# Startup RMS norm of x: the second token tile's sum of squares, its normalisation, and the semaphores around them

A Trainium2 kernel in raw Bass, reviewed for correctness before it was run.

## The reference

~~~python
import math
import jax, jax.numpy as jnp
from jax import lax
import numpy as np
D_MODEL = 2048
BATCH = 1
SEQ = 256
DEPTH = 1
CHUNK = 64
HEAD_DIM = 128
SWA_Q_HEADS = 8
SWA_KV_HEADS = 2
WINDOW = 128
WINDOW_CHUNKS = WINDOW // CHUNK
SB_HEADS = 8
SB_BLOCK = 128
DN_HEADS = 8
DN_CONV = 4
SWA_Q_W = SWA_Q_HEADS * HEAD_DIM
SWA_KV_W = SWA_KV_HEADS * HEAD_DIM
SB_W = SB_HEADS * HEAD_DIM
DN_W = DN_HEADS * HEAD_DIM
IN_WIDTHS = (SWA_Q_W, SWA_KV_W, SWA_KV_W,
             SB_W, SB_W, SB_W,
             3 * DN_W, DN_HEADS, DN_HEADS, DN_W,
             D_MODEL, D_MODEL, D_MODEL)
N_IN = sum(IN_WIDTHS)
N_GROUPS = 4
EXPERTS_PER_GROUP = 8
N_EXPERTS = N_GROUPS * EXPERTS_PER_GROUP
TOP_K = 2
D_EXPERT = 512
MOE_BLOCK = 128
PLE_DIM = 256
kernel_name = "hybrid_swa_stickbreak_gdn_hiermoe"
def rms_norm(x, gain, eps=1e-6):
    xf = x.astype(jnp.float32)
    y = xf * lax.rsqrt(jnp.mean(xf * xf, axis=-1, keepdims=True) + eps)
    return (y * gain.astype(jnp.float32)).astype(x.dtype)
def l2_norm(x, eps=1e-6):
    return x * lax.rsqrt(jnp.sum(x * x, axis=-1, keepdims=True) + eps)
def sliding_window_sink_attention(q, k, v, q_gain, k_gain, sinks):
    B, S, Hq, d = q.shape
    Hkv = k.shape[2]
    G = Hq // Hkv
    nC = S // CHUNK
    q = rms_norm(q, q_gain).astype(jnp.float32)
    k = rms_norm(k, k_gain).astype(jnp.float32)
    v = v.astype(jnp.float32)
    qc = q.reshape(B, nC, CHUNK, Hkv, G, d)
    kc = k.reshape(B, nC, CHUNK, Hkv, d)
    vc = v.reshape(B, nC, CHUNK, Hkv, d)
    def band(t):
        parts = [jnp.pad(t, ((0, 0), (j, 0), (0, 0), (0, 0), (0, 0)))[:, :nC]
                 for j in range(WINDOW_CHUNKS - 1, -1, -1)]
        return jnp.concatenate(parts, axis=2)
    kb, vb = band(kc), band(vc)
    offs = jnp.repeat(jnp.arange(WINDOW_CHUNKS - 1, -1, -1), CHUNK)
    valid = (jnp.arange(nC)[:, None] - offs[None, :]) >= 0
    scores = jnp.einsum('bcqhgd,bckhd->bchgqk', qc, kb) * (d ** -0.5)
    scores = jnp.where(valid[None, :, None, None, None, :], scores, -jnp.inf)
    sink = sinks.astype(jnp.float32).reshape(Hkv, G)[None, None, :, :, None, None]
    m = jnp.maximum(jnp.max(scores, axis=-1, keepdims=True), sink)
    e = jnp.exp(scores - m)
    probs = e / (jnp.sum(e, axis=-1, keepdims=True) + jnp.exp(sink - m))
    out = jnp.einsum('bchgqk,bckhd->bcqhgd', probs, vb)
    return out.reshape(B, S, Hq * d)
def stick_breaking_attention(q, k, v, q_gain, k_gain):
    B, S, H, d = q.shape
    q = rms_norm(q, q_gain).astype(jnp.float32) * (d ** -0.5)
    k = rms_norm(k, k_gain).astype(jnp.float32)
    v = v.astype(jnp.float32)
    outs = []
    for start in range(0, S, SB_BLOCK):
        end = start + SB_BLOCK
        z = jnp.einsum('bqhd,bkhd->bhqk', q[:, start:end], k[:, :end])
        causal = jnp.arange(end)[None, :] < (start + jnp.arange(SB_BLOCK))[:, None]
        log_not = jnp.where(causal, jax.nn.log_sigmoid(-z), 0.0)
        between = lax.cumsum(log_not, axis=3, reverse=True) - log_not
        a = jnp.where(causal, jnp.exp(jax.nn.log_sigmoid(z) + between), 0.0)
        outs.append(jnp.einsum('bhqk,bkhd->bqhd', a, v[:, :end]))
    return jnp.concatenate(outs, axis=1).reshape(B, S, H * d)
def causal_depthwise_conv(x, w):
    K = w.shape[0]
    S = x.shape[1]
    xp = jnp.pad(x, ((0, 0), (K - 1, 0), (0, 0)))
    y = xp[:, 0:S] * w[0]
    for j in range(1, K):
        y = y + xp[:, j:j + S] * w[j]
    return y
def gated_delta_net(q, k, v, a, b, z, a_log, dt_bias, out_gain):
    B, S, H, d = q.shape
    nC = S // CHUNK
    f32 = jnp.float32
    q = l2_norm(q.astype(f32)) * (d ** -0.5)
    k = l2_norm(k.astype(f32))
    v = v.astype(f32)
    beta = jax.nn.sigmoid(b.astype(f32))
    g = -jnp.exp(a_log.astype(f32)) * jax.nn.softplus(a.astype(f32) + dt_bias.astype(f32))
    def chunks(t):
        return t.reshape(B, nC, CHUNK, H, -1).transpose(0, 3, 1, 2, 4)
    qc, kc, vc = chunks(q), chunks(k), chunks(v)
    bc = chunks(beta[..., None])[..., 0]
    gc = lax.cumsum(chunks(g[..., None])[..., 0], axis=3)
    idx = jnp.arange(CHUNK)
    lower_incl = idx[:, None] >= idx[None, :]
    strict = idx[:, None] > idx[None, :]
    decay = jnp.exp(jnp.where(lower_incl, gc[..., :, None] - gc[..., None, :], -jnp.inf))
    kbeta = kc * bc[..., None]
    n_mat = -jnp.where(strict, jnp.einsum('bhncd,bhnkd->bhnck', kbeta, kc) * decay, 0.0)
    t_mat = jnp.eye(CHUNK, dtype=f32) + n_mat
    power = n_mat
    for _ in range(int(math.log2(CHUNK)) - 1):
        power = power @ power
        t_mat = t_mat + t_mat @ power
    u = t_mat @ (vc * bc[..., None])
    w = t_mat @ (kbeta * jnp.exp(gc)[..., None])
    attn_qk = jnp.where(lower_incl, jnp.einsum('bhncd,bhnkd->bhnck', qc, kc) * decay, 0.0)
    g_last = gc[..., -1]
    def step(state, xs):
        q_i, k_i, u_i, w_i, a_i, g_i, gl_i = xs
        v_new = u_i - w_i @ state
        o = (q_i * jnp.exp(g_i)[..., None]) @ state + a_i @ v_new
        state = (state * jnp.exp(gl_i)[..., None, None]
                 + jnp.einsum('bhck,bhcv->bhkv', k_i * jnp.exp(gl_i[..., None] - g_i)[..., None], v_new))
        return state, o
    xs = tuple(jnp.moveaxis(t, 2, 0) for t in (qc, kc, u, w, attn_qk, gc, g_last))
    state0 = jnp.zeros((B, H, d, d), f32)
    _, o = lax.scan(step, state0, xs)
    o = o.transpose(1, 0, 3, 2, 4).reshape(B, S, H, d)
    o = rms_norm(o, out_gain) * jax.nn.silu(z.astype(f32).reshape(B, S, H, d))
    return o.reshape(B, S, H * d)
def hierarchical_moe(h, w_group, b_group, w_router, b_router, w_gate, w_up, w_down):
    B, S, D = h.shape
    N = B * S
    hf = h.reshape(N, D)
    group_logits = (hf @ w_group).astype(jnp.float32) + b_group.astype(jnp.float32)
    group_probs = jax.nn.softmax(group_logits, axis=-1)
    group_idx = jnp.argmax(group_logits, axis=-1)
    group_p = jnp.take_along_axis(group_probs, group_idx[:, None], axis=1)[:, 0]
    exp_logits = ((hf @ w_router).astype(jnp.float32) + b_router.astype(jnp.float32)).reshape(
        N, N_GROUPS, EXPERTS_PER_GROUP)
    in_group = jnp.take_along_axis(exp_logits, group_idx[:, None, None], axis=1)[:, 0]
    top_vals, top_idx = lax.top_k(in_group, TOP_K)
    weights = jax.nn.softmax(top_vals, axis=-1) * group_p[:, None]
    expert_id = group_idx[:, None] * EXPERTS_PER_GROUP + top_idx
    M = N * TOP_K
    flat_e = expert_id.reshape(M)
    order = jnp.argsort(flat_e)
    sorted_e = flat_e[order]
    sorted_tok = order // TOP_K
    counts = jnp.bincount(flat_e, length=N_EXPERTS)
    padded = (counts + MOE_BLOCK - 1) // MOE_BLOCK * MOE_BLOCK
    pad_end = jnp.cumsum(padded)
    pad_start = pad_end - padded
    start = jnp.cumsum(counts) - counts
    dest = pad_start[sorted_e] + jnp.arange(M) - start[sorted_e]
    n_blocks = (M + N_EXPERTS * (MOE_BLOCK - 1) + MOE_BLOCK - 1) // MOE_BLOCK
    P = n_blocks * MOE_BLOCK
    buf_tok = jnp.zeros((P,), jnp.int32).at[dest].set(sorted_tok.astype(jnp.int32))
    x_buf = hf[buf_tok].reshape(n_blocks, MOE_BLOCK, D)
    block_e = jnp.minimum(jnp.searchsorted(pad_end, jnp.arange(n_blocks) * MOE_BLOCK, side='right'),
                          N_EXPERTS - 1)
    def expert_block(args):
        xb, e = args
        hid = jax.nn.silu(xb @ w_gate[e]) * (xb @ w_up[e])
        return hid @ w_down[e]
    y_buf = lax.map(expert_block, (x_buf, block_e)).reshape(P, D)
    y_sorted = y_buf[dest]
    w_sorted = weights.reshape(M)[order].astype(y_sorted.dtype)
    y = jax.ops.segment_sum(y_sorted * w_sorted[:, None], sorted_tok, num_segments=N)
    return y.reshape(B, S, D)
def setup_inputs(seed: int = 0) -> dict:
    key = jax.random.key(seed)
    ks = jax.random.split(key, 32)
    f32 = jnp.float32
    def normal(i, shape, fan_in):
        return jax.random.normal(ks[i], shape, f32) * (fan_in ** -0.5)
    def gain(i, shape):
        return 1.0 + 0.02 * jax.random.normal(ks[i], shape, f32)
    L = DEPTH
    return {
        "x": jax.random.normal(ks[0], (BATCH, SEQ, D_MODEL), f32),
        "p": jax.random.normal(ks[1], (DEPTH, BATCH, SEQ, PLE_DIM), f32),
        "mix_norm": gain(2, (L, D_MODEL)),
        "w_in": normal(3, (L, D_MODEL, N_IN), D_MODEL),
        "swa_q_norm": gain(4, (L, HEAD_DIM)),
        "swa_k_norm": gain(5, (L, HEAD_DIM)),
        "swa_sinks": 0.5 * jax.random.normal(ks[6], (L, SWA_Q_HEADS), f32),
        "sb_q_norm": gain(7, (L, HEAD_DIM)),
        "sb_k_norm": gain(8, (L, HEAD_DIM)),
        "dn_conv": normal(9, (L, DN_CONV, 3 * DN_W), DN_CONV),
        "dn_a_log": jnp.log(jax.random.uniform(ks[10], (L, DN_HEADS), f32, 1.0, 8.0)),
        "dn_dt_bias": 0.1 * jax.random.normal(ks[11], (L, DN_HEADS), f32),
        "dn_out_norm": gain(12, (L, HEAD_DIM)),
        "w_branch_a": normal(13, (L, SWA_Q_W, D_MODEL), SWA_Q_W),
        "w_branch_b": normal(14, (L, SB_W, D_MODEL), SB_W),
        "w_branch_c": normal(15, (L, DN_W, D_MODEL), DN_W),
        "w_out": normal(16, (L, D_MODEL, D_MODEL), D_MODEL),
        "ffn_norm": gain(17, (L, D_MODEL)),
        "w_group": normal(18, (L, D_MODEL, N_GROUPS), D_MODEL),
        "b_group": 0.01 * jax.random.normal(ks[19], (L, N_GROUPS), f32),
        "w_router": normal(20, (L, D_MODEL, N_EXPERTS), D_MODEL),
        "b_router": 0.01 * jax.random.normal(ks[21], (L, N_EXPERTS), f32),
        "w_e_gate": normal(22, (L, N_EXPERTS, D_MODEL, D_EXPERT), D_MODEL),
        "w_e_up": normal(23, (L, N_EXPERTS, D_MODEL, D_EXPERT), D_MODEL),
        "w_e_down": normal(24, (L, N_EXPERTS, D_EXPERT, D_MODEL), D_EXPERT),
        "ple_norm": gain(25, (L, D_MODEL)),
        "w_ple_gate": normal(26, (L, D_MODEL, D_MODEL), D_MODEL),
        "w_ple_proj": normal(27, (L, PLE_DIM, D_MODEL), PLE_DIM),
    }
def reference(x, p, mix_norm, w_in, swa_q_norm, swa_k_norm, swa_sinks, sb_q_norm, sb_k_norm,
              dn_conv, dn_a_log, dn_dt_bias, dn_out_norm, w_branch_a, w_branch_b, w_branch_c,
              w_out, ffn_norm, w_group, b_group, w_router, b_router, w_e_gate, w_e_up, w_e_down,
              ple_norm, w_ple_gate, w_ple_proj):
    B, S, _ = x.shape
    split_at = [int(c) for c in np.cumsum(IN_WIDTHS)[:-1]]
    for i in range(DEPTH):
        xn = rms_norm(x, mix_norm[i])
        proj = xn @ w_in[i]
        (aq, ak, av, bq, bk, bv, c_qkv, c_a, c_b, c_z, g_a, g_b, g_c) = jnp.split(proj, split_at, axis=-1)
        out_a = sliding_window_sink_attention(
            aq.reshape(B, S, SWA_Q_HEADS, HEAD_DIM), ak.reshape(B, S, SWA_KV_HEADS, HEAD_DIM),
            av.reshape(B, S, SWA_KV_HEADS, HEAD_DIM), swa_q_norm[i], swa_k_norm[i], swa_sinks[i])
        out_b = stick_breaking_attention(
            bq.reshape(B, S, SB_HEADS, HEAD_DIM), bk.reshape(B, S, SB_HEADS, HEAD_DIM),
            bv.reshape(B, S, SB_HEADS, HEAD_DIM), sb_q_norm[i], sb_k_norm[i])
        c_qkv = jax.nn.silu(causal_depthwise_conv(c_qkv, dn_conv[i]))
        cq, ck, cv = jnp.split(c_qkv, 3, axis=-1)
        out_c = gated_delta_net(
            cq.reshape(B, S, DN_HEADS, HEAD_DIM), ck.reshape(B, S, DN_HEADS, HEAD_DIM),
            cv.reshape(B, S, DN_HEADS, HEAD_DIM), c_a, c_b, c_z, dn_a_log[i], dn_dt_bias[i], dn_out_norm[i])
        merged = (jax.nn.sigmoid(g_a) * (out_a.astype(xn.dtype) @ w_branch_a[i])
                  + jax.nn.sigmoid(g_b) * (out_b.astype(xn.dtype) @ w_branch_b[i])
                  + jax.nn.sigmoid(g_c) * (out_c.astype(xn.dtype) @ w_branch_c[i]))
        x = x + merged @ w_out[i]
        x = x + hierarchical_moe(rms_norm(x, ffn_norm[i]), w_group[i], b_group[i], w_router[i],
                                 b_router[i], w_e_gate[i], w_e_up[i], w_e_down[i])
        ple_gate = jax.nn.sigmoid(rms_norm(x, ple_norm[i]) @ w_ple_gate[i])
        x = x + ple_gate * (p[i] @ w_ple_proj[i])
    return x
_drawn_inputs = setup_inputs
def setup_inputs(seed=0):
    import zlib
    import numpy as np
    out = dict(_drawn_inputs(seed))
    spreads = {}
    factors = {'swa_q_norm': 6.576,
     'swa_k_norm': 5.509,
     'swa_sinks': 8.0,
     'sb_q_norm': 19.036,
     'sb_k_norm': 10.722,
     'dn_dt_bias': 3.016,
     'dn_out_norm': 4.706,
     'b_group': 5.133,
     'b_router': 16.931,
     'ple_norm': 58.367,
     'ffn_norm': 2.801}
    for name, (base, spread) in spreads.items():
        noise = np.random.default_rng([zlib.crc32(name.encode()), seed]).standard_normal(out[name].shape)
        drawn = base * np.exp(spread * noise) if base else spread * noise
        out[name] = __import__('jax').numpy.asarray(drawn.astype(out[name].dtype))
    for name, factor in factors.items():
        out[name] = (out[name] * factor).astype(out[name].dtype)
    return out
~~~

## The kernel before

This version passed the check below.

Parts that the change does not touch are left out, as marked.

~~~python
import concourse.bass as bass
from concourse import mybir
from contextlib import ExitStack
F32 = mybir.dt.float32
F32R = mybir.dt.float32r
I32 = mybir.dt.int32
ALU = mybir.AluOpType
ACT = mybir.ActivationFunctionType
AX = mybir.AxisListType
ds = bass.ds
P = 128
D = 2048
KT = D // P
S = 256
TT = S // P
CH = 64
NCH = S // CH
NH = 8
SWQ, SWK, SWV = 0, 1024, 1280
SBQ, SBK, SBV = 1536, 2560, 3584
DNQ, DNK, DNV, DNAB, DNZ = 4608, 5632, 6656, 7680, 7696
GATE = 8720
N_IN = GATE + 3 * D
NE, NG, EPG = 32, 4, 8
DE = 512
WIN = 32
NSLOT = 2 * S
PLE = 256
HS = P ** -0.5
EPS = 1e-6
BIG = 1e30
F_NGC, F_BETA, F_BEG, F_KD, F_SINK, F_CONV = 0, 2, 4, 6, 8, 9
NF = 21
SMALL = 20
EXP_LN_SET = 6
PAIRS, PRO = 4, 4
NG_U, NU = 72, 88
def gate_units(i):
    return range(4) if i == 0 else range(6 * i - 2, 6 * i + 2)
def branch_units(i):
    return range(6 * i + 8, 6 * i + 10) if i < 11 else range(70, 72)
def out_units(n):
    return range(NG_U + 4 * n, NG_U + 4 * n + 4)
FIRST = 17
TRANSPOSE_AT = (26, 44, 62, 73)
PL_PIECE = (0, 1, 3, 4)
CHUNK_BANK = (0, 1, 2, 3, 4, 5, 0, 1)
ACC_BANK = (6, 4, 2, 0)
CHUNK_ORDER = (0, 1, 4, 5, 2, 3, 6, 7)
def hybrid_trunk(nc, x, p, mix_norm, w_in, swa_q_norm, swa_k_norm, swa_sinks, sb_q_norm, sb_k_norm, dn_conv,
                 dn_a_log, dn_dt_bias, dn_out_norm, w_branch_a, w_branch_b, w_branch_c, w_out, ffn_norm, w_group,
                 b_group, w_router, b_router, w_e_gate, w_e_up, w_e_down, ple_norm, w_ple_gate, w_ple_proj, out):
    ctx = ExitStack()
    with ctx:
        def sb(name, shape, dt=F32):
            return ctx.enter_context(nc.sbuf_tensor(name, shape, dt))
        sems = {}
        base = {name: (group, i) for group, names in (
            ("pool_step", ("iota", "ident", "consts")),
            ("pe_step", ("ksw_ss", "rows_bc", "abT", "vT", "ab_tok", "gc", "lT_mm", "logits", "pT_mm", "counts", "places", "slots")),
            ("act_step", ("x_rms0", "x_rms", "ksw_sq", "ksw_rt", "v_raw", "abT_sb", "vt_sw", "ab_sp", "gc_exp", "x1_rms", "gexps")),
            ("dve_step", ("eps", "rb", "kT_sw", "ab_v", "g", "gc_sb", "maxes", "chosen", "pT", "windows",
                          "jobs"))) for i, name in enumerate(names)}
        base.update(x3T_in=("xnT_in", 8))
        for b in range(PAIRS):
            base[f"ufull{b}"] = (f"full{b}", 16 * (1 + 2 * NH))
        base["u_hi"], base["u_lo"] = ("w_hi", PRO + 8 * NH), ("v_lo", 4 * NH + 2)
        for b in PL_PIECE:
            base[f"plfull{b}"] = (f"mfull{b}", 16 * (NE // 2 if b < 2 else NE))
        def sem(name):
            name = base.get(name, (name, 0))[0]
            if name not in sems:
                sems[name] = ctx.enter_context(nc.semaphore(name))
            return sems[name]
        def event(name, n):
            name, before = base.get(name, (name, 0))
            return sem(name), n + before
        ring_at = -(-nc.sbuf_base // 32) * 32
        ring = sb("ring", [P, 24576])
        x_tok_at = -(-nc.sbuf_base // 32) * 32
        x_tok = sb("x_tok", [P, TT, D])
        xnT_at = -(-nc.sbuf_base // 32) * 32
        xnT = sb("xnT", [P, KT, S])
        mo_at = -(-nc.sbuf_base // 32) * 32
        mo = sb("mo", [P, 10240])
        hp_at = -(-nc.sbuf_base // 32) * 32
        hp = sb("hp", [P, 4096])
        outs = mo[:, 4096:10240].rearrange("p (b h s) -> p b h s", b=3, h=NH)
        Gb = hp[:, 0:2048].rearrange("p (h s) -> p h s", h=NH)
        nBb = hp[:, 2048:4096].rearrange("p (h s) -> p h s", h=NH)
        slot = [ring[:, 2048 * s:2048 * s + 2048].rearrange("p (t n) -> p t n", t=KT) for s in range(8)]
        arenas = [[ring, 16384, 24576], [mo, 0, 4096]]
        def tmp(n):
            for a in arenas:
                if a[1] + n <= a[2]:
                    a[1] += n
                    return a[0][:, a[1] - n:a[1]]
            raise MemoryError(n)
        cv, ex = tmp(768), tmp(768)
        sq_sb, r_sb, qk_sb, qk_dn, vt_sw, sq_dn, r_dn = (tmp(512) for _ in range(7))
        am, smx = tmp(384), tmp(384)
        r_sw = tmp(256)
# ... lines 103 to 113 left out
        v_sb = v_sb.rearrange("p (t n) -> p t n", t=TT)
        vt_sw = vt_sw.rearrange("p (g n) -> p g n", g=2)
        raw_sb = sb("raw_sb", [P, 2, S])
        raw_dn = sb("raw_dn", [P, 3, 3 + S])
# ... lines 118 to 186 left out
        NPL = 8
# ... lines 188 to 191 left out
        bank = [ctx.enter_context(nc.psum_tensor(f"bank{i}", [P, 512], F32)) for i in range(8)]
        BLOCKS = (slice(0, CH), slice(CH, P))
# ... lines 194 to 213 left out
        def _(sp):
            for t in range(TT):
                sp.dma_start(x_tok[:, t, :], x.rearrange("a (t p) n -> p (a t) n", p=P)[:, t, :]).then_inc(sem(f"x_in{t}"), 16)
            sp.dma_start(ng[:], mix_norm.rearrange("a (t p) -> p (a t)", p=P)).then_inc(sem("ng_in"), 16)
            for s, c in enumerate((SWK, SWK + P, SWV, SWV + P)):
# ... lines 219 to 272 left out
            for u in range(NU):
                unit_load(u)
                if u == 74:
# ... lines 276 to 278 left out
                    sp.wait_ge(*event("unit_mm", gate_units(11)[3] + 1))
                    sp.dma_start(x_tok[:], x.rearrange("a (t p) n -> p (a t) n", p=P)).then_inc(sem("x_in"), 16)
                if u in (78, 80):
                    i = 4 + (u - 78) // 2
# ... lines 283 to 326 left out
        def _(pool):
# ... lines 328 to 334 left out
            pool.memset(masksw[:], 0.0)
            pool.drain()
            pool.tensor_copy(iota[:], ioi).then_inc(sem("iota"), 1)
            sel_(out=ident[:], in_=ident[:], compare_op=ALU.not_equal, fill=1.0, base=0, pattern=[[-1, P]],
# ... lines 339 to 347 left out
            sel_(out=sufc, in_=ones[:], compare_op=ALU.is_gt, fill=0.0, base=0, pattern=[[-1, P]], channel_multiplier=1)
            pool.drain()
            pool.memset(masksw[CH:P, 1, CH:P], -BIG)
            pool.drain()
            pool.memset(masksw[0:CH, 0, CH:P], -BIG)
            pool.memset(masksw[0:CH, 2, CH:P], -BIG)
            pool.drain()
            pool.memset(masksw[:, 1, 0:CH], -BIG)
            pool.tensor_scalar(desc[:, 0:NG], iota[:, 0:NG], -1.0, float(NG), ALU.mult, ALU.add)
            pool.tensor_scalar(desc[:, NG:NG + NE], iota[:, 0:NE], -1.0, float(NE), ALU.mult, ALU.add)
            pool.tensor_scalar(thr[:], iota[0:NE, 0:8], float(WIN), float(WIN), ALU.mult, ALU.add)
            pool.drain().then_inc(sem("consts"), 1)
            def lo(p, t):
                pool.wait_ge(*event("w_hi", t + 1))
                pool.tensor_tensor(wl[p][:], slot[p], wh[p][:], ALU.subtract).then_inc(sem("w_lo"), 1)
            for k in range(0, KT, 4):
                pool.wait_ge(*event("x_hi", k // 4 + 1))
                pool.tensor_tensor(xl[:, k:k + 4, 0:P], xnT[:, k:k + 4, 0:P], xh[:, k:k + 4, 0:P], ALU.subtract)\
                    .then_inc(sem("x_lo0"), 1)
            lo(1, 1)
            pool.wait_ge(*event("small_in", 16 * SMALL))
            pool.tensor_copy(abh[:], abw)
            pool.drain()
            pool.tensor_tensor(abl[:], abw, abh[:], ALU.subtract).then_inc(sem("ab_parts"), 1)
            def lo_pieces(p, t):
                pool.wait_ge(*event("w_hi", t + 1))
                for k in range(0, KT, 4):
                    i = pool.tensor_tensor(wl[p][:, k:k + 4, :], slot[p][:, k:k + 4, :], wh[p][:, k:k + 4, :], ALU.subtract)
                i.then_inc(sem("w_lo"), 1)
            for s in range(1, 8, 2):
                lo_pieces(s % PAIRS, s + PRO)
            with pool.Fori(1, NH) as h:
                for s in range(1, 8, 2):
                    lo_pieces(s % PAIRS, 8 * h + s + PRO)
            lo_pieces(1, 8 * NH + 1 + PRO)
            pool.wait_ge(*event("jobs", 1))
            pool.memset(swT, 0.0)
            pool.memset(ysb, 0.0)
            pool.drain().then_inc(sem("y"), 1)
        @block.tensor
        def _(pe):
            mm = pe.matmul
            pe.wait_ge(*event("ident", 1))
            def transposes(src, ready, evac, base):
                for i in range(8):
                    t, k = i // 4, 4 * (i % 4)
                    if i % 4 == 0:
                        pe.wait_ge(*event(ready, base // 4 + t + 1))
                    if i >= 4:
                        pe.wait_ge(*event(evac, base + i - 3))
                    for j in range(4):
                        m = pe.transpose(bank[2 + i % 4][:, j * P:j * P + P], src(t, k + j), ident[:])
                    m.then_inc(sem(evac + "_in"), 1)
            transposes(lambda t, k: x_n[:, t, k * P:k * P + P], "x_n", "xnT", 0)
            def tile(to, p, t, lo, part=0, parts=1, hold=None):
                steps = [(w_, x_, k) for w_, x_ in ((wh[p], xh), (wh[p], xl), (wl[p], xh)) for k in range(KT)]
                n = len(steps) // parts
                if part == 0:
                    pe.wait_ge(*event("w_hi", t + 1))
                for i in range(part * n, part * n + n):
                    w_, x_, k = steps[i]
                    if parts == 1 and i == KT:
                        pe.wait_ge(*event("x_lo0", 4))
                        pe.wait_ge(*event("x_lo1", 4))
                    if i == 2 * KT:
                        pe.wait_ge(*event(*lo))
                    if hold and i == part * n + n - 1:
                        hold()
                    m = mm(to, w_[:, k, :], x_[:, k, :], start=(i == 0), stop=(i == len(steps) - 1))
                return m
            pe.wait_ge(*event("x_hi", 8))
            for g in range(2):
                tile(bank[0][:, g * S:g * S + S], g, g, ("w_lo" if g else "v_lo", 1)).then_inc(sem("tile_mm"), 1)
            tile(bank[1][:, 0:S], 2, 2, ("v_lo", 2)).then_inc(sem("tile_mm"), 1)
            pe.wait_ge(*event("ksw_sq", 1))
            mm(bank[2][:], ones[:], sq_sb, start=True, stop=True).then_inc(sem("ksw_ss"), 1)
            tile(bank[1][:, S:2 * S], 3, 3, ("v_lo", 3)).then_inc(sem("tile_mm"), 1)
            pe.wait_ge(*event("small_in", 16 * SMALL))
            pe.wait_ge(*event("consts", 1))
            mm(bank[6][:, 0:60], ones[0:1, :], rows[0:1, 0:60], start=True, stop=True).then_inc(sem("rows_bc"), 1)
            pe.wait_ge(*event("ab_parts", 1))
            for i, (w_, x_) in enumerate(((abh, xh), (abh, xl), (abl, xh))):
                for k in range(KT):
                    m = mm(bank[7][0:16, 0:S], w_[:, k, :], x_[:, k, :], start=(i + k == 0), stop=(i == 2 and k == KT - 1))
            m.then_inc(sem("abT"), 1)
            pe.wait_ge(*event("v_raw", 1))
            for i in range(2 * TT):
                m = pe.transpose(bank[3][:, i * P:i * P + P], sq_dn[:, i * P:i * P + P], ident[:])
            m.then_inc(sem("vT"), 1)
            PIECES = ((0, 6), (6, 12), (12, 20), (20, 32))
            def wide(h, q, hold=None):
                s = q // 4
                p, to = s % PAIRS, bank[s % 2]
                if q % 4 == 0:
                    if not (isinstance(h, int) and 8 * h + s < 2):
                        pe.wait_ge(*event("raw", 8 * h + s - 1))
                    pe.wait_ge(*event("w_hi", 8 * h + s + PRO + 1))
                for i in range(*PIECES[q % 4]):
                    if i == KT:
                        pe.wait_ge(*(event("v_lo", 4 * h + s // 2 + 4) if s % 2 == 0 else event("w_lo", 4 * h + s // 2 + 2)))
                    if hold and i == PIECES[q % 4][1] - 1:
                        hold()
                    if i < KT:
# ... lines 451 to 583 left out
            wide(0, 0)
            pe.wait_ge(*event("abT_sb", 1))
            pe.wait_ge(*event("rb", 1))
            for t in range(TT):
# ... lines 588 to 603 left out
            with pe.Fori(1, NH) as h:
                mix(h - 1, h, lambda q, hold=None: wide(h, q, hold))
            def unit(u, to, hi, lo, k0, first, last, a=0, b=24, hold=None):
                p = u % PAIRS
                steps = [(x_, w_, t, k) for x_, w_ in ((hi, uh), (lo, uh), (hi, ul)) for t in range(TT) for k in range(4)]
# ... lines 609 to 622 left out
            tok = lambda t: slice(t * P, t * P + P)
            def gate_unit(i, j, a=0, b=24, hold=None):
                unit(gate_units(i)[j], bank[2 * (i % 2):2 * (i % 2) + 2], lambda k, t: xh[:, k, tok(t)],
                     lambda k, t: xl[:, k, tok(t)], 4 * j, j == 0, j == 3, a, b, hold)
            def first_gates(q, hold=None):
                if q == 0:
                    pe.wait_ge(*event("raw", 8 * NH))
# ... lines 630 to 716 left out
            O = rt[:, 6]
# ... lines 718 to 833 left out
            def ple_mm(u, t, product, ks=range(8), first=False, last=False):
                x_, w_ = ((x3h, plh[u % 2]), (x3l, plh[u % 2]), (x3h, pll[u % 4]))[product]
                for k in ks:
                    m = mm(bank[ACC_BANK[u // 2] + t][:], x_[:, 8 * (u % 2) + k, t * P:t * P + P], w_[:, k, :],
                           start=(first and k == 0), stop=(last and k == 7))
                return m
            pe.wait_ge(*event("y", w0 + more + 2))
# ... lines 841 to 847 left out
            for q in range(4):
# ... lines 849 to 853 left out
                for product in range(2):
                    for t in range(TT):
                        pe.wait_ge(*event(("x3_hi", "x3_lo")[product], CHUNK_ORDER.index(4 * t + q) + 1))
                        m = ple_mm(u, t, product, ks, first=(q == 0 and product == 0))
                if q % 2:
                    m.then_inc(sem("plh_used"), 1)
            for u in range(2):
                pe.wait_ge(*event("p_lo", u + 1))
                for t in range(TT):
                    m = ple_mm(u, t, 2, last=(u == 1))
                m.then_inc(sem("ple_used"), 1)
            for u in range(2, NPL - 1):
                pe.wait_ge(*event("p_hi", 2 * u + 2))
                for product in range(3):
                    if product == 2:
                        pe.wait_ge(*event("p_lo", u + 1))
                    for t in range(TT):
                        m = ple_mm(u, t, product, first=(u % 2 == 0 and product == 0), last=(u % 2 == 1 and product == 2))
                    if product == 1:
                        m.then_inc(sem("plh_used"), 1)
                m.then_inc(sem("ple_used"), 1)
            pe.wait_ge(*event("p_hi", 16))
            for t in range(TT):
                for product in range(3):
                    if product == 2:
                        pe.wait_ge(*event("p_lo", 8))
                    m = ple_mm(NPL - 1, t, product, last=(product == 2))
                m.then_inc(sem("ple_used"), 1)
        def bc(ap, shape):
            return ap.to_broadcast(shape)
        @block.scalar
        def _(act):
            def f(out, in_, func, **kw):
                return act.activation(out, in_, func, **kw)
            def load_exp_ln():
                act.add_instruction(mybir.InstLoadActFuncSet(act_func_set_id=EXP_LN_SET, name=nc.get_next_instruction_name(),
                                                             engine=mybir.EngineType.Activation))
            def inverse_root(to, of, scale):
                f(to, of, ACT.Ln, scale=scale, bias=epsb[:, 0:1])
                act.drain()
                return f(to, to, ACT.Exp, scale=-0.5)
            load_exp_ln()
            act.wait_ge(*event("eps", 1))
            for t in range(TT):
                act.wait_ge(*event(f"x_in{t}", 16))
                f(dump, x_tok[:, t, :], ACT.Square, accum_out=rs2[:, t:t + 1])
                act.drain()
                inverse_root(rs2[:, 4 + t:5 + t], rs2[:, t:t + 1], 1.0 / D).then_inc(sem("x_rms" if t else "x_rms0"), 1)
            def hi(h, s):
                p, before = s % PAIRS, 0 if isinstance(h, int) and h < 0 else 1 + 2 * h + s // PAIRS
                act.wait_ge(*event(f"full{p}", 16 * (before + 1)))
                f(wh[p][:], slot[p], ACT.Copy).then_inc(sem("w_hi"), 1)
            def x_hi(t):
                for k in range(0, KT, 4):
                    act.wait_ge(*event("xnT", 4 * t + k // 4 + 1))
                    f(xh[:, k:k + 4, t * P:t * P + P], xnT[:, k:k + 4, t * P:t * P + P], ACT.Copy).then_inc(sem("x_hi"), 1)
            x_hi(0)
            hi(-1, 0)
            x_hi(1)
            hi(-1, 1)
            hi(-1, 2)
            hi(-1, 3)
            act.wait_ge(*event("tile_mm", 2))
            f(sq_sb, bank[0][:], ACT.Square).then_inc(sem("ksw_sq"), 1)
            act.wait_ge(*event("ksw_ss", 1))
            inverse_root(r_sb, bank[2][:], 1.0 / P).then_inc(sem("ksw_rt"), 1)
            act.wait_ge(*event("tile_mm", 4))
            f(sq_dn, bank[1][:], ACT.Copy).then_inc(sem("v_raw"), 1)
            hi(0, 0)
            act.wait_ge(*event("abT", 1))
            f(abT[0:16, :], bank[7][0:16, 0:S], ACT.Copy).then_inc(sem("abT_sb"), 1)
            act.wait_ge(*event("vT", 1))
            f(vt_sw, bank[3][:].rearrange("p (g n) -> p g n", g=2), ACT.Copy).then_inc(sem("vt_sw"), 1)
            hi(0, 1)
            act.wait_ge(*event("ab_v", 1))
            f(gt[:, 1, :], gt[:, 0, :], ACT.Abs)
            f(gt[:, 3, 0:8], rb[:, 8:16], ACT.Exp)
            f(gt[:, 5, :].rearrange("p (t h) -> p t h", t=TT), ab_psum[:, :, 8:16], ACT.Exp, scale=-1.0)
            act.drain()
            f(gt[:, 1, :], gt[:, 1, :], ACT.Exp, scale=-1.0)
            act.drain()
            f(gt[:, 1, :], gt[:, 1, :], ACT.Ln, bias=1.0).then_inc(sem("ab_sp"), 1)
            act.wait_ge(*event("gc_sb", 1))
            f(gt[:, 1, :], gt[:, 6, :], ACT.Exp)
            f(head[:, F_KD:F_KD + 2, :], gt[:, 7, :].rearrange("p (t h) -> p t h", t=TT), ACT.Exp)\
                .then_inc(sem("gc_exp"), 1)
            def decay_rows(i):
                act.wait_ge(*event("diag_mm", i + 1))
                t, hq = i // 4, (i // 2) % 2
                f(Gb[:, 4 * hq:4 * hq + 4, t * P:t * P + P], bank[4][:].rearrange("p (h n) -> p h n", h=4), ACT.Copy)
                act.drain().then_inc(sem("Gb"), 1)
            def mix(n, evac, hi, sigmoid_conv):
                act.drain()
                act.wait_ge(*event("raw", 8 * n - 2))
                f(sq_sb, raw_sb[:, :, :].rearrange("p a s -> p (a s)"), ACT.Square).then_inc(sem("sb_sq"), 1)
                act.wait_ge(*event("dn_silu", n))
                f(sq_dn, cv[:, 0:2 * S], ACT.Square).then_inc(sem("dn_sq"), 1)
                act.wait_ge(*event("raw", 8 * n))
                f(sq_sw, raw_sw, ACT.Square).then_inc(sem("sw_sq"), 1)
                load_exp_ln()
                act.wait_ge(*event("sb_ss", n))
                inverse_root(r_sb, bank[5][:], 1.0 / P).then_inc(sem("sb_rt"), 1)
                evac(0)
                act.wait_ge(*event("head", n))
                act.wait_ge(*event("dn_ss", n))
                inverse_root(r_dn, bank[5][:], 1.0).then_inc(sem("dn_rt"), 1)
                hi(2)
                act.wait_ge(*event("sw_ss", n))
                inverse_root(r_sw, bank[5][:, 0:S], 1.0 / P).then_inc(sem("sw_rt"), 1)
                act.wait_ge(*event("sb_vT", n))
                f(v_sb, bank[2][:, 0:S].rearrange("p (t n) -> p t n", t=TT), ACT.Copy).then_inc(sem("sb_v"), 1)
                hi(3)
                evac(1)
# ... lines 967 to 991 left out
                f(pm[BLOCKS[0], :, :], nT_psum[BLOCKS[0], :, 0:CH], ACT.Copy)
                f(pm[BLOCKS[1], :, :], nT_psum[BLOCKS[1], :, CH:P], ACT.Copy).then_inc(sem("dn_roundp"), 1)
                f(n21[BLOCKS[1], :, :], nT_psum[BLOCKS[1], :, 0:CH], ACT.Copy).then_inc(sem("dn_n21"), 1)
                act.wait_ge(*event("sw_prT", n))
                f(pT, bank[4][:, 0:384], ACT.Copy).then_inc(sem("sw_pT"), 1)
                hi(5)
                for r in range(5):
                    act.wait_ge(*event("dn_sqr", 6 * n - 5 + r))
                    f(pm, pm_psum, ACT.Copy).then_inc(sem("dn_roundp"), 1)
                    if r == 0:
                        act.wait_ge(*event("sw_av", n))
# ... lines 1003 to 1014 left out
                act.wait_ge(*event("dn_y", n))
                f(yt[0:CH, :, :, :], yt_psum, ACT.Copy).then_inc(sem("dn_yt"), 1)
                evac(4)
                act.wait_ge(*event("dn_w", n))
                f(nwT, bank[7][:, 0:P], ACT.Copy, scale=-1.0).then_inc(sem("dn_nw"), 1)
                hi(7)
                evac(5)
# ... lines 1022 to 1024 left out
                act.wait_ge(*event("dn_o", n))
                f(sq_dn[:, 0:S], bank[4][:, 0:S], ACT.Square).then_inc(sem("dn_osq"), 1)
                hi(9)
                evac(7)
                act.wait_ge(*event("dn_oss", n))
                inverse_root(r_dn[:, 0:S], bank[5][:, 0:S], 1.0 / P).then_inc(sem("dn_ort"), 1)
            def conv_sig(n):
                act.wait_ge(*event("dn_conv", n))
# ... lines 1033 to 1041 left out
            def unit_hi(u):
                act.wait_ge(*event(f"ufull{u % PAIRS}", 16 * (u // PAIRS + 1)))
                f(uh[u % PAIRS], unit_slot[u % PAIRS], ACT.Copy).then_inc(sem("u_hi"), 1)
            def sig(i):
                act.wait_ge(*event("unit_mm", gate_units(i)[3] + 1))
# ... lines 1047 to 1061 left out
            def o_hi(b):
                f(oh[:, b, :, :], outs[:, b, :, :], ACT.Copy).then_inc(sem("o_hi"), 1)
            mix(NH, lambda s: o_hi(s - 4) if s in (4, 5) else None, unit_hi, lambda: sig(0))
            unit_hi(10)
# ... lines 1066 to 1078 left out
            act.wait_ge(*event("lT_mm", 1))
            f(lT, bank[6][0:NG + NE, 0:S], ACT.Copy).then_inc(sem("lT"), 1)
            x1_squares(3)
            for t in range(TT):
                f(sm[:, 8 + 4 * t:12 + 4 * t], sm[:, 4 * t:4 * t + 4], ACT.Copy, accum_out=rs2[:, t:t + 1])
            act.drain()
            inverse_root(rs2[:, 4:6], rs2[:, 0:2], 1.0 / D).then_inc(sem("x1_rms"), 1)
            act.drain()
            for t in range(TT):
                f(h_tok[:, t, :, :], x_tok[:, t, :].rearrange("p (c k) -> p k c", k=KT), ACT.Copy,
                  scale=rs2[:, 4 + t:5 + t]).then_inc(sem("h_tok"), 1)
            act.wait_ge(*event("maxes", 1))
            f(rsm[:, 8, :], rsm[:, 7, :], ACT.Exp)
            for t in range(TT):
                f(lg[:, t, 0:NG], lg[:, t, 0:NG], ACT.Exp, bias=rsm[:, 6, t:t + 1], accum_out=rsm[:, 9, t:t + 1])
            act.drain().then_inc(sem("gexps"), 1)
            def window(v):
                act.wait_ge(*event("gate_mm", v))
                f(eg, bank[0][:, 0:P], ACT.Sigmoid).then_inc(sem("gate_sig"), 1)
                act.wait_ge(*event("swT_mm", v))
                f(swT, bank[2][:, 0:S].rearrange("p (t n) -> p t n", t=TT), ACT.Copy).then_inc(sem("swT"), 1)
                act.wait_ge(*event("hT_mm", v))
                f(hT, bank[2][:, S:S + P], ACT.Copy).then_inc(sem("hidT"), 1)
                act.wait_ge(*event("y_mm", v))
                f(ysb, bank[3][:], ACT.Copy).then_inc(sem("y"), 1)
            act.wait_ge(*event("jobs", 1))
            with act.Fori(0, NE) as e:
# ... lines 1106 to 1109 left out
            def chunk_hi(i):
                t, j = i // 4, i % 4
                act.wait_ge(*event("x3T_in", i + 1))
                f(x3h[:, 4 * j:4 * j + 4, t * P:t * P + P], bank[CHUNK_BANK[i]][:].rearrange("p (k n) -> p k n", k=4), ACT.Copy)\
                    .then_inc(sem("x3_hi"), 1)
            def ple_hi(q):
# ... lines 1116 to 1121 left out
                for k in range(4 * half, 4 * half + 4):
                    i = f(plh[u % 2][:, k, :], pl_slot[u % 4][:, k, :], ACT.Copy,
                          scale=ngp[:, 8 * (u % 2) + k:8 * (u % 2) + k + 1])
                i.then_inc(sem("p_hi"), 1)
            chunk_hi(0)
            chunk_hi(1)
            ple_hi(0)
            chunk_hi(4)
            chunk_hi(5)
            ple_hi(1)
            chunk_hi(2)
            chunk_hi(3)
            chunk_hi(6)
            chunk_hi(7)
            ple_hi(2)
            ple_hi(3)
            load_exp_ln()
            for t in range(TT):
                f(dump3, x_tok[:, t, :], ACT.Square, accum_out=rs2[:, t:t + 1])
                act.drain()
            inverse_root(rs2[:, 4:6], rs2[:, 0:2], 1.0 / D)
            act.drain()
            for q in range(4, 8):
                ple_hi(q)
            for n in range(4):
                for t in range(TT):
                    act.wait_ge(*event("ple_used", 2 * n + 2 if n < 3 else 8 + t))
                    if n:
                        act.wait_ge(*event("result", 2 * n - 1 + t))
                    f(pe_e[t], bank[ACC_BANK[n] + t][:], ACT.Sigmoid, scale=rs2[:, 4 + t:5 + t]).then_inc(sem("ple_sig"), 1)
                for q in range(4 * n + 8, min(4 * n + 12, 2 * NPL)):
                    ple_hi(q)
        @block.vector
        def _(dve):
            tt, ts, stt = dve.tensor_tensor, dve.tensor_scalar, dve.scalar_tensor_tensor
            def nxt():
                dve.drain()
            dve.memset(epsb[:], EPS).then_inc(sem("eps"), 1)
            dve.memset(raw_dn[:, :, 0:3], 0.0)
            dve.wait_ge(*event("iota", 1))
            def x_norm(t):
                dve.wait_ge(*event("x_rms" if t else "x_rms0", 1))
                ts(x_n[:, t, :], x_tok[:, t, :], rs2[:, 4 + t:5 + t], None, ALU.mult).then_inc(sem("x_n"), 1)
            x_norm(0)
            dve.wait_ge(*event("ng_in", 16))
            for i in range(8):
                t, k = i // 4, 4 * (i % 4)
                if i == 2:
                    x_norm(1)
                dve.wait_ge(*event("xnT_in", i + 1))
                tt(xnT[:, k:k + 4, t * P:t * P + P], bank[2 + i % 4][:].rearrange("p (k n) -> p k n", k=4),
                   bc(ng[:, k:k + 4].unsqueeze(2), [P, 4, P]), ALU.mult).then_inc(sem("xnT"), 1)
            for k in range(0, KT, 4):
                dve.wait_ge(*event("x_hi", 5 + k // 4))
                tt(xl[:, k:k + 4, P:S], xnT[:, k:k + 4, P:S], xh[:, k:k + 4, P:S], ALU.subtract).then_inc(sem("x_lo1"), 1)
            def lo(p, t):
                dve.wait_ge(*event("w_hi", t + 1))
                tt(wl[p][:], slot[p], wh[p][:], ALU.subtract).then_inc(sem("v_lo"), 1)
            lo(0, 0)
            lo(2, 2)
            lo(3, 3)
            dve.wait_ge(*event("small_in", 16 * SMALL))
            for part in range(3):
                c = F_CONV + 4 * part
                dve.tensor_copy(head[:, c:c + 4, :], convw[:, 8 * part:8 * part + 8, :].rearrange("p h j -> p j h"))
            ts(gains[:, 5:6], gains[:, 2:3], HS, None, ALU.mult)
            ts(gains[:, 6:7], gains[:, 0:1], HS, None, ALU.mult)
            dve.wait_ge(*event("rows_bc", 1))
            dve.tensor_copy(rb[:, 0:60], bank[6][:, 0:60]).then_inc(sem("rb"), 1)
            nxt()
            dve.tensor_copy(head[:, F_SINK, :], rb[:, 16:24])
            dve.wait_ge(*event("ksw_rt", 1))
            stt(kT_sw[:].rearrange("p g s -> p (g s)"), bank[0][:], gains[:, 1:2], r_sb, ALU.mult, ALU.mult)\
                .then_inc(sem("kT_sw"), 1)
            lo(0, 4)
            dve.wait_ge(*event("ab_tok", 1))
            tth = lambda a: a.rearrange("p (t h) -> p t h", t=TT)
            g_ = lambda i: tth(gt[:, i, :])
            tt(g_(0), ab_psum[:, :, 0:8], bc(rb[:, 0:8].unsqueeze(1), [P, TT, 8]), ALU.add).then_inc(sem("ab_v"), 1)
            dve.wait_ge(*event("ab_sp", 1))
            stt(g_(2), g_(0), 0.0, g_(1), ALU.max, ALU.add)
            ts(gt[:, 5, :], gt[:, 5, :], 1.0, None, ALU.add)
            nxt()
            stt(g_(4), g_(2), -1.0, bc(gt[:, 3, 0:8].unsqueeze(1), [P, TT, 8]), ALU.mult, ALU.mult).then_inc(sem("g"), 1)
            dve.reciprocal(head[:, F_BETA:F_BETA + 2, :], g_(5))
            dve.wait_ge(*event("gc", 1))
            dve.tensor_copy(gt[:, 6:8, :].rearrange("p i n -> p (i n)"), bank[7][:, 0:32]).then_inc(sem("gc_sb"), 1)
            nxt()
            ts(head[:, F_NGC:F_NGC + 2, :], g_(6), -1.0, None, ALU.mult)
            dve.wait_ge(*event("gc_exp", 1))
            tt(head[:, F_BEG:F_BEG + 2, :], g_(1), head[:, F_BETA:F_BETA + 2, :], ALU.mult)
            def add_halves(s, h):
# ... lines 1214 to 1246 left out
            dve.wait_ge(*event("Gb", 4))
            dve.wait_ge(*event("vt_sw", 1))
            dve.drain().then_inc(sem("head"), 1)
            def tap(j, n):
                if j == 0:
# ... lines 1252 to 1265 left out
            def mix(n, next_tap, next_silu, lo, evac):
# ... lines 1267 to 1278 left out
                G = Gb[:, one, :].rearrange("p a s -> p (a s)")
# ... lines 1280 to 1285 left out
                dve.wait_ge(*event("sw_rt", n))
                stt(q_sw, raw_sw, gains[:, 6:7], r_sw, ALU.mult, ALU.mult).then_inc(sem("sw_q"), 1)
                dve.wait_ge(*event("sb_ln", n))
                stt(sp, bank[3][:, 0:384], 0.0, za, ALU.max, ALU.add)
# ... lines 1290 to 1299 left out
                nxt()
                ts(sm[:, 2:4], sm[:, 0:2], hs[:, F_SINK:F_SINK + 1], -1.0, ALU.max, ALU.mult).then_inc(sem("sw_max"), 1)
                dve.wait_ge(*event("dn_dec", n))
                dve.wait_ge(*event("dn_kk", n))
# ... lines 1304 to 1321 left out
                ts(smx[:, 0:P], smx[:, 0:P], sm[:, 10:11], None, ALU.mult)
                ts(smx[:, P:3 * P], smx[:, P:3 * P], sm[:, 11:12], None, ALU.mult).then_inc(sem("sw_pr"), 1)
                evac(2)
                lo(4)
# ... lines 1326 to 1405 left out
            def x1_add(n):
                dve.wait_ge(*event("unit_mm", out_units(n)[3] + 1))
                dve.wait_ge(*event("x_in", 16))
                for t in range(TT):
                    o = x_tok[:, t, n * 512:n * 512 + 512]
# ... lines 1411 to 1438 left out
            R = lambda i: rsm[:, i, :]
            b8 = lambda i, w: bc(rsm[:, i, :].unsqueeze(2), [P, TT, w])
            dve.wait_ge(*event("x1_rms", 1))
            for t in range(TT):
                stt(lg[:, t, :], bank[7][:, 36 * t:36 * t + 36], rs2[:, 4 + t:5 + t], rb[:, 24:60], ALU.mult, ALU.add)
# ... lines 1444 to 1485 left out
            O = rt[:, 6]
# ... lines 1487 to 1495 left out
            nxt()
            ts(nwb, bc(thr[:, 0:1], [NE, P]), 1.0, None, ALU.add).then_inc(sem("windows"), 1)
            dve.wait_ge(*event("gexps", 1))
            ts(R(10), R(8), 1.0, None, ALU.add)
            nxt()
# ... lines 1501 to 1513 left out
            nxt()
            ts(posw[:, 0:2, :], rt[:, 9], 1.0, None, ALU.subtract).then_inc(sem("hidden"), 1)
            dve.wait_ge(*event("slots", 1))
            dve.tensor_copy(jobs[0:1, 2, :], bank[2][0:1, 0:32])
            dve.tensor_copy(jobs[0:1, 1, :], bank[2][0:1, 32:64])
            ts(jobs[0:1, 0, :], bank[2][0:1, 64:96], 1.0, None, ALU.subtract).then_inc(sem("jobs"), 1)
            dve.engine_nop().then_inc(sem("x2"), 1)
            nxt()
# ... lines 1522 to 1600 left out
            def result(n):
                for t in range(TT):
# ... lines 1603 to 1605 left out
                    nxt()
                    tt(x_tok[:, t, c], x_tok[:, t, c], pe_e[t], ALU.add).then_inc(sem("result"), 1)
            for u in range(4):
                ple_lo(u)
# ... lines 1610 to 1614 left out
_INS = ["x", "p", "mix_norm", "w_in", "swa_q_norm", "swa_k_norm", "swa_sinks", "sb_q_norm", "sb_k_norm", "dn_conv",
# ... lines 1616 to 1618 left out
def kernel(**inputs):
# ... lines 1620 to 1624 left out
    for name in _INS:
        a = _np.ascontiguousarray(inputs[name])
        arrays[f"in_{name}"] = a
        args.append(nc.dram_tensor(f"in_{name}", a.shape, mybir.dt.from_np(a.dtype), kind="ExternalInput").ap())
    args.append(nc.dram_tensor("out_0", (1, S, D), F32, kind="ExternalOutput").ap())
# ... lines 1630 to 1633 left out
~~~

## The change

The change shortens the serial start of the kernel by sharing the first RMS norm between two engines. VectorE computes the sum of squares of the second token tile while ScalarE handles the first. ScalarE then takes the inverse root for the second tile and writes its normalised copy, so VectorE can evacuate the first tile's transposes without a break. The `x_rms` step leaves the ScalarE step counter, and two new semaphores, `x_ss` and `x_n1`, carry the new hand-offs.

~~~diff
--- before.py
+++ after.py
@@ -57,9 +57,9 @@
         sems = {}
         base = {name: (group, i) for group, names in (
             ("pool_step", ("iota", "ident", "consts")),
             ("pe_step", ("ksw_ss", "rows_bc", "abT", "vT", "ab_tok", "gc", "lT_mm", "logits", "pT_mm", "counts", "places", "slots")),
-            ("act_step", ("x_rms0", "x_rms", "ksw_sq", "ksw_rt", "v_raw", "abT_sb", "vt_sw", "ab_sp", "gc_exp", "x1_rms", "gexps")),
+            ("act_step", ("x_rms0", "ksw_sq", "ksw_rt", "v_raw", "abT_sb", "vt_sw", "ab_sp", "gc_exp", "x1_rms", "gexps")),
             ("dve_step", ("eps", "rb", "kT_sw", "ab_v", "g", "gc_sb", "maxes", "chosen", "pT", "windows",
                           "jobs"))) for i, name in enumerate(names)}
         base.update(x3T_in=("xnT_in", 8))
         for b in range(PAIRS):
@@ -390,9 +390,11 @@
             pe.wait_ge(*event("ident", 1))
             def transposes(src, ready, evac, base):
                 for i in range(8):
                     t, k = i // 4, 4 * (i % 4)
-                    if i % 4 == 0:
+                    if i == 4 and ready == "x_n":
+                        pe.wait_ge(*event("x_n1", 1))
+                    elif i % 4 == 0:
                         pe.wait_ge(*event(ready, base // 4 + t + 1))
                     if i >= 4:
                         pe.wait_ge(*event(evac, base + i - 3))
                     for j in range(4):
@@ -893,13 +895,18 @@
                 act.drain()
                 return f(to, to, ACT.Exp, scale=-0.5)
             load_exp_ln()
             act.wait_ge(*event("eps", 1))
-            for t in range(TT):
-                act.wait_ge(*event(f"x_in{t}", 16))
-                f(dump, x_tok[:, t, :], ACT.Square, accum_out=rs2[:, t:t + 1])
-                act.drain()
-                inverse_root(rs2[:, 4 + t:5 + t], rs2[:, t:t + 1], 1.0 / D).then_inc(sem("x_rms" if t else "x_rms0"), 1)
+            act.wait_ge(*event("x_in0", 16))
+            f(dump, x_tok[:, 0, :], ACT.Square, accum_out=rs2[:, 0:1])
+            act.drain()
+            inverse_root(rs2[:, 4:5], rs2[:, 0:1], 1.0 / D).then_inc(sem("x_rms0"), 1)
+            act.wait_ge(*event("x_ss", 1))
+            inverse_root(rs2[:, 5:6], rs2[:, 1:2], 1.0 / D)
+            act.drain()
+            for c in range(0, D, 1024):
+                i = f(x_n[:, 1, c:c + 1024], x_tok[:, 1, c:c + 1024], ACT.Copy, scale=rs2[:, 5:6])
+            i.then_inc(sem("x_n1"), 1)
             def hi(h, s):
                 p, before = s % PAIRS, 0 if isinstance(h, int) and h < 0 else 1 + 2 * h + s // PAIRS
                 act.wait_ge(*event(f"full{p}", 16 * (before + 1)))
                 f(wh[p][:], slot[p], ACT.Copy).then_inc(sem("w_hi"), 1)
@@ -1158,17 +1165,16 @@
                 dve.drain()
             dve.memset(epsb[:], EPS).then_inc(sem("eps"), 1)
             dve.memset(raw_dn[:, :, 0:3], 0.0)
             dve.wait_ge(*event("iota", 1))
-            def x_norm(t):
-                dve.wait_ge(*event("x_rms" if t else "x_rms0", 1))
-                ts(x_n[:, t, :], x_tok[:, t, :], rs2[:, 4 + t:5 + t], None, ALU.mult).then_inc(sem("x_n"), 1)
-            x_norm(0)
+            dve.wait_ge(*event("x_in1", 16))
+            stt(mo[:, 6144:8192], x_tok[:, 1, :], 1.0, x_tok[:, 1, :], ALU.mult, ALU.mult, accum_out=rs2[:, 1:2])
+            dve.drain().then_inc(sem("x_ss"), 1)
+            dve.wait_ge(*event("x_rms0", 1))
+            ts(x_n[:, 0, :], x_tok[:, 0, :], rs2[:, 4:5], None, ALU.mult).then_inc(sem("x_n"), 1)
             dve.wait_ge(*event("ng_in", 16))
             for i in range(8):
                 t, k = i // 4, 4 * (i % 4)
-                if i == 2:
-                    x_norm(1)
                 dve.wait_ge(*event("xnT_in", i + 1))
                 tt(xnT[:, k:k + 4, t * P:t * P + P], bank[2 + i % 4][:].rearrange("p (k n) -> p k n", k=4),
                    bc(ng[:, k:k + 4].unsqueeze(2), [P, 4, P]), ALU.mult).then_inc(sem("xnT"), 1)
             for k in range(0, KT, 4):
~~~

## The check

The check is the build for the chip, then a run in the instruction-level simulator with its race detector on. The run must end, and the outputs must be finite and agree with the reference within bounds. The ways it can end:

A. it passes
B. a data race: two accesses to the same memory (SBUF, PSUM or DRAM) that nothing orders, a PSUM bank conflict among them
C. a semaphore race: a wait that different increments can meet, or an increment or clear that is not ordered with a wait and can change what the wait sees
D. deadlock or hang: instructions wait on each other for ever, whether the build finds the cycle, the simulator stops, or the run times out
E. NaN or inf turns up in an output or on the way
F. wrong values: finite, but they differ from the reference by more than the check allows
G. a read of memory that was never written or still holds another tile's data, or an access out of bounds
H. the build refuses the kernel: no space, an operand or instruction that the hardware rules do not allow, or a check of the builder such as low-precision accumulation
I. the chip stops the program with an error

## The review, before the run

**Step counter.** `act_step` loses the name `x_rms`, and ScalarE loses the matching increment: the second `inverse_root` has no `then_inc`. The visible order of increments is `x_rms0`, `ksw_sq`, `ksw_rt`, `v_raw`, `abT_sb`, `vt_sw`, `ab_sp`, `gc_exp`, `x1_rms`, `gexps`, which matches the new tuple. `event("ksw_sq", 1)` now waits for 2, and `ksw_sq` is the second increment. A leftover `x_rms` wait in an omitted line would hang, but none is visible.

**New semaphores.** `x_ss` is raised once by `dve.drain().then_inc(sem("x_ss"), 1)` and waited for at 1. `x_n1` is raised once, on the second of two in-order copies. `x_n` is now raised once, and the transposes wait for it at 1 when `i == 0`. At `i == 4` the PE waits for `x_n1`. The two added semaphores must fit the budget, whose total cannot be seen.

**Deadlock.** VectorE waits for `iota`, `x_in1`, then `x_rms0`. ScalarE waits for `eps` and `x_in0`, raises `x_rms0`, and only then waits for `x_ss`. VectorE raises `x_ss` before it waits for `x_rms0`. There is no cycle.

**`rs2`.** VectorE writes column 1 through `accum_out`, and the drain publishes it before ScalarE reads it. ScalarE writes column 5, drains, and then uses it as the copy's scale. Columns 0 and 4 keep their old order. The statistics touch disjoint columns.

**`x_tok[:, 1, :]`.** VectorE waits for `x_in1` itself. ScalarE gets that order through `x_ss`, the same kind of transitive order the old code used.

The later overwrite matters more. The reload of `x_tok` after the last gate, and the old position of `x_norm(1)` at `i == 2`, suggest that `xh` lies over `x_tok`. With four-byte elements, `xh[:, 8:16, :]` would cover token tile 1. The old code made ScalarE's write there wait through `xnT` 3 for VectorE's read.

Now the last read is ScalarE's own copy, ahead of `x_hi(0)` in its program. That leaves a write after a read on one in-order queue with no drain between. The Trainium skill's VectorE page reports a stale read-after-write hazard on one engine, which is a different case. This order should hold, though it depends on how the detector treats it. VectorE's read is closed by its drain and `x_ss`.

**`x_n[:, 1, :]`.** ScalarE writes it and the PE reads it after `x_n1`. The old writer had waited for `iota`. ScalarE inherits that wait, because VectorE raises `x_ss` after `dve.wait_ge(*event("iota", 1))`.

**Scratch `mo[:, 6144:8192]`.** This is exactly `outs[:, 1]`, because `outs` starts at 4096 with 2048 words per branch. Its attention output comes much later. The arena uses only `mo[:, 0:4096]`. If `x_n` shared this range, either tile would be safe: tile 0 is written by VectorE after the drain, and tile 1 by ScalarE after `x_ss`. The open question is whether `dump` or an early small load sits there; those definitions are left out. A separate literal beside `dump` suggests a distinct block.

**Numerics.** `stt(..., 1.0, ..., ALU.mult, ALU.mult, accum_out=...)` yields x², and the accumulator should add over 2048 elements. The scale `1.0 / D` and `epsb` are unchanged. If the accumulator reduced with `op1` instead, tile 1 would be wrong, but a sum is the ordinary meaning. ScalarE `Copy` with a pointer scale is already used for `h_tok`. All of this appears to be fp32.

**Legality and PSUM.** The two VectorE inputs are the same SBUF operand, so they start in the same quadrant. No new PSUM access appears. The transposes still wait for evacuation before reusing banks 2 to 5.

The place that deserves the least trust is the reuse of `x_tok` tile 1 on ScalarE, together with the scratch range in `mo`. In both, an order formerly carried between engines, or an unseen placement, decides the outcome. What can be seen is ordered.

Chances: A 74%, B 11%, C 1%, D 4%, E 1%, F 4%, G 1%, H 4%, I 0%.

Forecast: A.

## The result

The version failed with a data race.

~~~text
RaceCondition: Single-core race (core 0)
WRITE(xhl_49) without proper synchronization with prior op READ(x_tok) which is Activation instruction #6, but this WRITE is only synchronized with Activation instructions through #5.
Prior Instruction I-6767 : ACT Activation out=[dt.float32@hp_set+2048:[[4096, 128], [1, 1024]]] in=[dt.float32@x_tok_set+2048:[[4096, 128], [1, 1024]], 0, dt.float32@rs2_set+5:[[8, 128], [1, 1]], 0] func=ActivationFunctionType.Copy 
Current Instruction I-6774 : ACT Activation wait:S[xnT]>=3 out=[dt.float32r@xhl_49_set+2048:[[8192, 128], [256, 4], [1, 128]]] in=[dt.float32@xnT_set+2048:[[4096, 128], [256, 4], [1, 128]], 0, 1, 0] func=ActivationFunctionType.Copy  update:S[x_hi]++1
~~~

## The repair

A later version passed the same check. Against the failing version:

~~~diff
--- before.py
+++ after.py
@@ -900,18 +900,19 @@
             f(dump, x_tok[:, 0, :], ACT.Square, accum_out=rs2[:, 0:1])
             act.drain()
             inverse_root(rs2[:, 4:5], rs2[:, 0:1], 1.0 / D).then_inc(sem("x_rms0"), 1)
             act.wait_ge(*event("x_ss", 1))
             inverse_root(rs2[:, 5:6], rs2[:, 1:2], 1.0 / D)
             act.drain()
             for c in range(0, D, 1024):
                 i = f(x_n[:, 1, c:c + 1024], x_tok[:, 1, c:c + 1024], ACT.Copy, scale=rs2[:, 5:6])
             i.then_inc(sem("x_n1"), 1)
+            act.drain()
             def hi(h, s):
                 p, before = s % PAIRS, 0 if isinstance(h, int) and h < 0 else 1 + 2 * h + s // PAIRS
                 act.wait_ge(*event(f"full{p}", 16 * (before + 1)))
                 f(wh[p][:], slot[p], ACT.Copy).then_inc(sem("w_hi"), 1)
             def x_hi(t):
                 for k in range(0, KT, 4):
                     act.wait_ge(*event("xnT", 4 * t + k // 4 + 1))
                     f(xh[:, k:k + 4, t * P:t * P + P], xnT[:, k:k + 4, t * P:t * P + P], ACT.Copy).then_inc(sem("x_hi"), 1)
             x_hi(0)
~~~

## Why

The fault is a write after a read on ScalarE with nothing that the checker accepts as order between the two.

**The read.** The change gave ScalarE the normalisation of token tile 1: `i = f(x_n[:, 1, c:c + 1024], x_tok[:, 1, c:c + 1024], ACT.Copy, scale=rs2[:, 5:6])`, in two pieces. Counting ACTIVATEs from the start: the Square is 1, the first Ln and Exp are 2 and 3, the second Ln and Exp are 4 and 5, and the copies are 6 (`c = 0`) and 7 (`c = 1024`). The message's prior instruction has input `x_tok_set+2048` with 1024 elements, which is the copy at `c = 0`, and the message calls it #6.

**The write.** `xh` shares memory with `x_tok`, as the report of `WRITE(xhl_49)` against `READ(x_tok)` shows. The current instruction writes from offset 2048 with pattern `[256, 4], [1, 128]`. Since 8 × 256 = 2048, this is `x_hi(0)` at `k = 8`, its third trip, and it carries `wait:S[xnT]>=3`. If both tensors start at the same address, it covers words between 2048 and 2943, inside the copy's 2048 to 3071.

**What orders them.** The last drain before the copies stands after the second `inverse_root`, that is after ACTIVATE 5. This is the message's "through #5". The wait on `xnT` adds nothing. Increment 3 comes from VectorE's evacuation `i = 2`, which waits for PE group `i = 2`. On the PE, the waits ahead of that group are for `ident` and for `x_n` at 1, which is token tile 0. The PE waits for `x_n1` only at `i == 4`, so the copies enter the chain first at `xnT` 5. Nothing that reaches the write at `xnT` 3 proves that copy 6 has finished.

On that layout the first two trips of `x_hi(0)` fall on token tile 0. Its ScalarE read is followed by a drain, and VectorE's read of it raises `x_n`, which feeds the `xnT` chain. The fourth trip (offset 3072, `xnT` 4) has the same gap against copy 7; the report names the third trip alone.

**Why the old version passed.** ScalarE's Square of each tile was followed by `act.drain()`. The last reader of tile 1 was VectorE, in `x_norm(1)` at `i == 2`, ahead of the `tt` that raises `xnT` to 3. The existing wait therefore carried that read to ScalarE. The change moved the read to the writer's own engine and so lost this order.

**The repair.** One line, `act.drain()` after `i.then_inc(sem("x_n1"), 1)`. It stands after both copies and before `x_hi(0)`, so it covers trips three and four together. The diff holds nothing else. It adds a real completion order rather than hiding the pair: the Trainium skill's "PSUM — Partial Sum Buffer" says that a drain waits for the engine to go fully idle. An `act.wait_ge(*event("x_n1", 1))` at the same place might also serve (not run).

The evidence does not settle whether the undrained order could ever give wrong values.

## On a chip

Probably only the checker objects, though no run on a chip shows it. The skill calls ScalarE's queue strict FIFO, and copy 7 and two `x_hi` writes lie between copy 6 and the reported write; the Trainium skill's "ScalarE: Activation LUTs" gives only about 93 ns of overlap between back-to-back ACTIVATEs. No skill page measures a write after a read between two ScalarE instructions.

## The review in hindsight

The review found the pair and chose another letter. It inferred that `xh` lies over `x_tok`, computed that `xh[:, 8:16, :]` covers token tile 1, and wrote: "That leaves a write after a read on one in-order queue with no drain between." It also gave this place, together with the scratch range in `mo`, the least trust.

The step that went wrong is the next one: "This order should hold, though it depends on how the detector treats it." It relied on queue order, which the detector did not accept here. Calling the skill's read-after-write hazard "a different case" was correct, but it did not show that a write after a read would be accepted. The check includes a race detector, so what the detector accepts was the question to decide.

The code pointed to the answer. Many same-engine dependences in the visible code are closed with `act.drain()`, `nxt()` or `pool.drain()`, and the deleted loop had `act.drain()` right after each Square of `x_tok`. Tracing `xnT` 3 back through the PE would have shown that `x_n1` enters only at `i == 4`, so no semaphore filled the gap. With both found, B deserved far more than 11%.

## What to carry to other kernels

When a read moves to another engine, list every later write to the same memory, aliases included, and find again what orders each one after the read. A wait that covered the old reader may not cover the new one, so trace the awaited count back to the increments it really depends on. If reader and writer are now compute instructions on the same engine (ScalarE, VectorE or GpSimd), do not count program order as order for the race detector: look for a drain, or a wait whose chain includes the reader's completion.
